# A change to a kernel

A Trainium2 kernel in Tile for eight cores. Each change is traced through the code before it is run; then its result is given, and at the end why.

## The inputs

From the reference program:

~~~python
D_MODEL = 1024
BATCH = 1
SEQ = 256
DEPTH = 2
GRID_W = 64
CTX_LEN = 256
N_MIXERS = 2
D_FF = 4 * D_MODEL
CONV_WIDTH = 31
CONV_DIM = D_MODEL
MLSTM_INNER = 2 * D_MODEL
MLSTM_HEADS = 4
MLSTM_HEAD_DIM = MLSTM_INNER // MLSTM_HEADS
QKV_CONV_WIDTH = 5
CHUNK = 128
N_A = (DEPTH + 1) // 2
N_B = DEPTH // 2
ALPHA = (2 * DEPTH) ** 0.25
BETA = (8 * DEPTH) ** -0.25
LN_EPS = 1e-5
kernel_name = 'hybrid_conformer_mlstm_dit_block'
_drawn_inputs = setup_float32
def setup_float32(seed: int = 0) -> dict:
    key = jax.random.key(0)
    ks = iter(jax.random.split(key, 48))
    def nrm(shape, scale):
        return jax.random.normal(next(ks), shape, jnp.float32) * scale
    D, E, H = D_MODEL, MLSTM_INNER, MLSTM_HEADS
    i_bias = nrm((N_B, 2, H), 0.1)
    f_bias = jnp.linspace(3.0, 6.0, H)[None, None, :] + nrm((N_B, 2, H), 0.1)
    b_gate = jnp.concatenate([i_bias[:, 0], f_bias[:, 0], i_bias[:, 1], f_bias[:, 1]], axis=-1)
    return {
        'x': nrm((BATCH, SEQ, D), 1.0),
        'c': nrm((BATCH, D), 1.0),
        'ctx': nrm((BATCH, CTX_LEN, D), 1.0),
        'c_ctx': nrm((D,), 1.0),
        'ada_w': nrm((DEPTH, D, 6 * D), 0.5 * D ** -0.5),
        'ada_b': nrm((DEPTH, 6 * D), 0.02),
        'ln1_g': 1.0 + nrm((DEPTH, D), 0.05),
        'ln1_b': nrm((DEPTH, D), 0.02),
        'ln2_g': 1.0 + nrm((DEPTH, D), 0.05),
        'ln2_b': nrm((DEPTH, D), 0.02),
        'mlp_w1': nrm((DEPTH, D, D_FF), D ** -0.5),
        'mlp_w2': nrm((DEPTH, D_FF, D), BETA * D_FF ** -0.5),
        'conv_w_pw1': nrm((N_A, D, 2 * CONV_DIM), D ** -0.5),
        'conv_b_pw1': nrm((N_A, 2 * CONV_DIM), 0.02),
        'conv_w_dw': nrm((N_A, CONV_WIDTH, CONV_DIM), CONV_WIDTH ** -0.5),
        'conv_b_dw': nrm((N_A, CONV_DIM), 0.02),
        'conv_ln_g': 1.0 + nrm((N_A, CONV_DIM), 0.05),
        'conv_ln_b': nrm((N_A, CONV_DIM), 0.02),
        'conv_w_pw2': nrm((N_A, CONV_DIM, D), BETA * CONV_DIM ** -0.5),
        'conv_b_pw2': nrm((N_A, D), 0.02),
        'ml_w_up': nrm((N_B, D, 2 * E), D ** -0.5),
        'ml_w_conv': nrm((N_B, QKV_CONV_WIDTH, E), QKV_CONV_WIDTH ** -0.5),
        'ml_b_conv': nrm((N_B, E), 0.02),
        'ml_w_q': nrm((N_B, E, E), E ** -0.5),
        'ml_w_k': nrm((N_B, E, E), E ** -0.5),
        'ml_w_v': nrm((N_B, E, E), E ** -0.5),
        'ml_w_gate': nrm((N_B, 3 * E, 4 * H), (3 * E) ** -0.5),
        'ml_b_gate': b_gate,
        'ml_w_o': nrm((N_B, E, 2 * E), E ** -0.5),
        'ml_b_o': nrm((N_B, 2 * E), 0.02),
        'ml_gn_g': 1.0 + nrm((N_B, E), 0.05),
        'ml_skip': 1.0 + nrm((N_B, E), 0.05),
        'ml_w_down': nrm((N_B, E, D), BETA * E ** -0.5),
    }
def setup_float32(seed=0):
    import zlib
    import numpy as np
    out = dict(_drawn_inputs(seed))
    spreads = {}
    factors = {'ada_b': 3.146,
     'conv_b_pw1': 8.0,
     'conv_b_dw': 8.0,
     'conv_ln_g': 8.0,
     'conv_ln_b': 22.548,
     'conv_b_pw2': 8.0,
     'ml_b_conv': 8.0,
     'ml_b_o': 25.839,
     'ml_gn_g': 28.757,
     'ml_skip': 27.235}
    for name, (base, spread) in spreads.items():
        noise = np.random.default_rng([zlib.crc32(name.encode()), seed]).standard_normal(out[name].shape)
        drawn = base * np.exp(spread * noise) if base else spread * noise
        out[name] = __import__('jax').numpy.asarray(drawn.astype(out[name].dtype))
    for name, factor in factors.items():
        out[name] = (out[name] * factor).astype(out[name].dtype)
    return out
def setup_inputs():
    return {k: jnp.asarray(v).astype(jnp.bfloat16) for k, v in setup_float32(0).items()}
~~~

## The kernel

This version passes the check below. Parts that the changes do not touch are left out, as marked.

~~~python
import ml_dtypes
import numpy as np
from concourse import bass, mybir
from concourse.libnrt import (
    TRN2_NUM_CORES_PER_NODE,
    PhysicalAddress,
    get_dma_mask_from_physical,
    logical_to_physical_core_id,
)
ALL = ("core_a", "core_b", "hbm")
GROUPS = [list(range(8))]
BF = mybir.dt.bfloat16
F32 = mybir.dt.float32
OP = mybir.AluOpType
AF = mybir.ActivationFunctionType
AX = mybir.AxisListType
ALPHA = 4.0 ** 0.25
EPS = 1e-5
T = 32
ADD, MUL, SUB, MAX, MIN = OP.add, OP.mult, OP.subtract, OP.max, OP.min
def input_shard_spec():
    return {
        "c": (None, ALL),
        "c_ctx": (ALL,),
        "ada_w": (None, ALL, None),
        "mlp_w1": (None, None, ALL),
        "mlp_w2": (None, ALL, None),
# ... lines 28 to 38 left out
def kernel(tc, ins, outs):
    with (
        tc.sbuf_pool(name="sb", bufs=1) as sb,
        tc.psum_pool(name="ps", bufs=8) as pp,
    ):
        Kernel(tc, ins, outs, sb, pp).run()
class Kernel:
    def __init__(self, tc, ins, outs, sb, pp):
        self.tc, self.nc, self.ins, self.outs, self.sb, self.pp = tc, tc.nc, ins, outs, sb, pp
        self.flip = 0
        self.gate = None
    def t(self, name, shape, dt=BF, tag=None, bufs=1):
        if tag is None:
            return self.sb.tile(shape, dt, name=name)
        return self.sb.tile(shape, dt, name=name, tag=tag, bufs=bufs)
    def psum(self, dt=F32):
        return self.pp.tile([128, 512 if dt == F32 else 1024], dt, name="ps")
    def load(self, out, in_, eng=None):
        ld = (eng or self.nc.sync).dma_start(out=out, in_=in_)
        if self.gate is not None:
            self.tc.add_manual_dep(
                ld.ins,
                self.gate.ins.name,
                mybir.DependencyInfo(mybir.DependencyClass.Sync, mybir.DependencyReason.DATA),
                reason="bulk load yields the DMA queues to the exchange",
            )
        return ld
    def after_send(self):
        self.gate = self.cc.last_trigger
    def evac(self, out, in_):
        self.flip ^= 1
        if self.flip:
            self.nc.scalar.copy(out=out, in_=in_)
        else:
            self.nc.vector.tensor_copy(out=out, in_=in_)
    def tt(self, out, a, b, op, eng=None):
        (eng or self.nc.vector).tensor_tensor(out=out, in0=a, in1=b, op=op)
    def send(self, out, in_, **pattern):
        sem = self.cc.sems[self.sent]
        self.sent += 1
        inc = self.cc.remote_dma_broadcast_einops(out, in_, remote_sem=sem, **pattern)
        self.cc.wait_inc(sem, inc, acquire=[out])
    def gather(self, out, in_):
        self.send(out, in_, repeat="R p f -> S p R f")
    def a2a(self, out, in_):
        self.send(out, in_, rearrange="R p S f -> S p R f")
    def run(self):
        t = self.t
        self.ar = [t(f"ar{i}", [128, 8, n], F32) for i, n in enumerate((32, 64))] * 2
        self.cr = [t(f"cr{s}", [128, 8, T]) for s in range(2)]
        ug0, ug1 = [t(f"ug0{s}", [128, 8, 256]) for s in range(2)], [t(f"ug1{s}", [128, 8, 256], tag=f"ug1{s}") for s in range(2)]
        prr = [t(f"prr{s}", [128, 8, 256]) for s in range(2)]
        self.ug = [ug0, ug1, [None, ug0[1]]]
        self.prr = [prr, [None, prr[1]], [None, prr[0]]]
        self.og = ug0[0]
        self.xmg = [t(f"xmg{s}", [128, 8, 512]) for s in range(2)]
        self.xcg = [t(f"xcg{s}", [128, 8, 512]) for s in range(2)]
        self.gr = t("gr", [128, 8, 16], F32)
        self.sr = t("sr", [128, 1024])
        self.st7r = t("st7r", [128, 8, 4], F32)
        shared = [*self.ar[0:2], *self.cr, *ug0, *ug1, *prr, *self.xmg, *self.xcg, self.gr, self.sr, self.st7r]
        self.sent = 0
        with self.tc.collective(replica_groups=GROUPS, shared_outs=[b[:] for b in shared], sems=24) as cc:
            self.cc = cc
            E = mybir.EngineType
            with self.tc.manual_schedule(engines={E.PE, E.DVE, E.Activation}):
                self.body()
    def body(self):
        nc, t, ins = self.nc, self.t, self.ins
        V, S, P, PE = nc.vector, nc.scalar, nc.gpsimd, nc.tensor
# ... lines 109 to 113 left out
        sel[0:4] = np.tile(np.eye(4), (1, 32))
# ... lines 115 to 123 left out
        self.load(cv[:, 1:2], ins["c"][0].rearrange("(p o) -> p o", o=1), S)
        awa, awb = [t("awa0", [128, 2048], tag="wd")], [t("awb0", [128, 4096], tag="wq")]
        self.load(awa[0][:], ins["ada_w"][0][:, 0:2048])
        cb = t("cb", [128, 7, 128])
        rA, rB, rC, rL = [t(f"r{n}", [128, 128]) for n in "ABCL"]
        self.load(cb[:].rearrange("p a b -> p (a b)"), ctab[:], S)
        self.load(rA[48:79], ins["conv_w_dw"][0], S)
        self.load(rA[0:48], vec(ins["ada_b"][0:1]), S)
        self.load(rA[81:82], ins["conv_b_dw"][:], S)
        sil = t("sil", [128, 2])
        S.activation(out=sil[:], in_=cv[:], func=AF.Silu)
        ident = cb[:, 0]
        self.ident = ident
        xf = [t(f"xf{s}", [128, 2, 1024], tag="k4", bufs=3) for s in range(2)]
        xsrc = (ins["ctx"][0], ins["x"][0])
        self.load(xf[0][:], xsrc[0].rearrange("(a p) d -> p a d", p=128))
        self.load(rA[79:81], ins["conv_b_pw1"][0].rearrange("(h c) -> h c", h=2)[:, bass.ds(pid * 128, 128)])
        wp1 = t("wp1", [128, 8, 2, 128], tag="wp1")
        def load_wp1(h):
            self.load(wp1[:, :, h], ins["conv_w_pw1"][0].rearrange("(k p) (h c) -> p k h c", p=128, h=2)[:, :, h, bass.ds(pid * 128, 128)])
        load_wp1(1)
        eps = t("eps", [128, 1], F32)
        V.memset(eps[:], EPS)
        self.eps = eps
        self.nh = t("nh", [128, 2], F32)
        V.memset(self.nh[:], -0.5)
        one = t("one", [128, 128])
        V.memset(one[:], 1.0)
        pA, pB, pC, pL = [t(f"p{n}", [128, 128], F32) for n in "ABCL"]
        def params(dst, src, n):
            ps = self.psum(BF)
            PE.transpose(ps[:, 0:n], src[0:n], ident[0:n, 0:n])
            V.tensor_copy(out=dst[:, 0:n], in_=ps[:, 0:n])
        av = [t(f"av{l}", [128, 48, 2], F32) for l in range(2)]
        def ada(l, m0, m1, i):
            n = (m1 - m0) * 2
            ps = self.psum()
            for m in range(m0, m1):
                PE.matmul(ps[:, 2 * (m - m0):2 * (m - m0) + 2], (awa[l][:, m * 128:(m + 1) * 128] if m < 16 else awb[l][:, (m - 16) * 128:(m - 15) * 128]), sil[:], start=True, stop=True)
            snd = t(f"as{i}", [128, n], F32)
            V.tensor_copy(out=snd[:], in_=ps[:, 0:n])
            self.gather(self.ar[i][:], snd[:])
        def ada_sum(l, m0, m1, i):
            o = av[l][:, m0:m1]
            V.tensor_reduce(out=o, in_=self.ar[i][:].rearrange("p r (m c) -> p m c r", c=2), op=ADD, axis=AX.X)
            self.tt(o, o, (pA, pB)[l][:, m0:m1].unsqueeze(2).to_broadcast([128, m1 - m0, 2]), ADD)
        def two(ap):
            return ap.unsqueeze(2).to_broadcast([128, 8, 2])
        ada(0, 0, 16, 0)
        self.after_send()
        load_wp1(0)
        self.load(xf[1][:], xsrc[1].rearrange("(a p) d -> p a d", p=128))
        self.load(awb[0][:], ins["ada_w"][0][:, 2048:6144])
        wp2 = t("wp2", [128, 8, 1024], tag="big")
        vp2 = ins["conv_w_pw2"][0].rearrange("(k p) d -> p k d", p=128)
        self.load(wp2[:, 0:4], vp2[:, 0:4])
        self.load(wp2[:, 4:8], vp2[:, 4:8])
        xo = t("xo", [128, 2, 256])
        for s in range(2):
            self.load(xo[:, s], xsrc[s][bass.ds(pid * T, T), :].rearrange("t (m f) -> (t m) f", m=4))
        for i, n in enumerate(("conv_ln_g", "conv_ln_b", "conv_b_pw2")):
            self.load(rL[8 * i:8 * i + 8], vec(ins[n][:]))
        self.load(rB[0:48], vec(ins["ada_b"][1:2]))
        g4 = t("g4", [4, 8, 256], tag="k4", bufs=3)
        for i, n in enumerate(("ln1_g", "ln1_b", "ln2_g", "ln2_b")):
            self.load(rB[48 + 16 * i:64 + 16 * i], vec(ins[n][:]))
            self.load(g4[:, 2 * i:2 * i + 2], ins[n][:, :].rearrange("l (m f) -> m l f", m=4))
        params(pA, rA, 82)
        dg = t("dg", [128, 31, 128], tag="wv")
        for j in range(31):
            w = pA[:, 48 + j:49 + j]
            if j % 3:
                V.tensor_scalar_mul(out=dg[:, j], in0=ident, scalar1=w)
            else:
                S.activation(out=dg[:, j], in_=ident, func=AF.Copy, scale=w)
        hbg = t("hbg", [128, 1], F32)
        V.tensor_scalar_mul(out=hbg[:], in0=pA[:, 80:81], scalar1=0.5)
        cf = t("cf", [128, 6, 128], F32)
        P.tensor_copy(out=cf[:], in_=cb[:, 0:6])
        self.cf = cf
        def turn(s):
            ps = [self.psum(BF) for _ in range(2)]
            for k in range(8):
                for a in range(2):
                    PE.transpose(ps[k // 4][:, (k % 4) * 256 + a * 128:(k % 4) * 256 + (a + 1) * 128], xf[s][:, a, k * 128:(k + 1) * 128], ident)
            return ps
        sc1 = t("sc1", [128, 8, 2], F32)
        def pw1(s, px):
            u = t(f"u{s}", [128, 8, 256], tag="k4", bufs=3)
            for k in range(8):
                src = px[k // 4][:, (k % 4) * 256:(k % 4 + 1) * 256]
                if k % 2:
                    S.activation(out=u[:, k], in_=src, func=AF.Identity, scale=sc1[:, k, s:s + 1], bias=av[0][:, k, s:s + 1])
                else:
                    V.tensor_scalar(out=u[:, k], in0=src, scalar1=sc1[:, k, s:s + 1], scalar2=av[0][:, k, s:s + 1], op0=MUL, op1=ADD)
            pg, pa = self.psum(), self.psum()
            for h, p_ in ((1, pg), (0, pa)):
                for k in range(8):
                    PE.matmul(p_[:, 0:256], wp1[:, k, h], u[:, k], start=k == 0, stop=k == 7)
                if h:
                    yield
            th = t(f"th{s}", [128, 256], tag="kh", bufs=12)
            S.activation(out=th[:], in_=pg[:, 0:256], func=AF.Tanh, scale=0.5, bias=hbg[:])
            ah = t(f"ah{s}", [128, 256], tag="kh", bufs=12)
            V.tensor_scalar(out=ah[:], in0=pa[:, 0:256], scalar1=pA[:, 79:80], scalar2=0.5, op0=ADD, op1=MUL)
            glu = t(f"glu{s}", [128, 256], tag="kh", bufs=12)
            V.scalar_tensor_tensor(out=glu[:], in0=th[:], scalar=1.0, in1=ah[:], op0=ADD, op1=MUL)
            return glu
        def conv(s, glu):
            rows, L = (1, 256) if s == 0 else (4, 64)
            pc = self.psum()
            ov = pc[:, 0:256].rearrange("p (r l) -> p r l", l=L)
            iv = glu[:].rearrange("p (r l) -> p r l", l=L)
            order = [15] + [j for j in range(31) if j != 15]
            for n_, j in enumerate(order):
                d = j - 15
                a, b = max(0, -d), L - max(0, d)
                PE.matmul(ov[:, :, a:b], dg[:, j], iv[:, :, a + d:b + d], start=n_ == 0, stop=n_ == 30)
                if n_ % 10 == 9:
                    yield
            c_ = t(f"cs{s}", [128, 8, T], tag="kh", bufs=12)
            S.activation(out=c_[:].rearrange("p r t -> p (r t)"), in_=pc[:, 0:256], func=AF.Identity, bias=pA[:, 81:82])
            self.a2a(self.cr[s][:], c_[:])
            self.after_send()
        px0 = turn(0)
        ada_sum(0, 0, 16, 0)
        V.tensor_scalar_add(out=sc1[:], in0=av[0][:, 8:16], scalar1=1.0)
        glu = self.run_gen(pw1(0, px0))
        self.drain(conv(0, glu))
        px1 = turn(1)
        w1, w2 = [], []
        def load_w1(l):
            w1.append(t(f"w1{l}", [128, 8, 512], tag="w1"))
            self.load(w1[l][:], ins["mlp_w1"][l].rearrange("(k p) f -> p k f", p=128))
        def load_w2(l):
            w2.append(t(f"w2{l}", [128, 4, 1024], tag="w2"))
            self.load(w2[l][:], ins["mlp_w2"][l].rearrange("(k p) f -> p k f", p=128))
        load_w1(0)
        def glu1():
            self.glu1 = yield from pw1(1, px1)
        q1 = glu1()
        self.drain(q1, 1)
        gt = t("gt", [128, 8, 256])
        self.gt = gt
        def late_params():
            params(pB, rB, 112)
            for i in range(4):
                ps = self.psum()
                PE.matmul(ps[:], cb[0:4, 6], g4[:, 2 * i:2 * i + 2].rearrange("p a b -> p (a b)"), start=True, stop=True)
                S.copy(out=gt[:, 2 * i:2 * i + 2].rearrange("p a b -> p (a b)"), in_=ps[:])
        sc2 = t("sc2", [128, 8, 2], F32)
        G2, B2, G3, B3, G4, B4 = [t(n, [128, 8, 2], F32) for n in ("G2", "B2", "G3", "B3", "G4", "B4")]
        lnp = lambda base, l: pB[:, base + 8 * l:base + 8 * l + 8]
        g1, b1, g2, b2 = 48, 64, 80, 96
        def fold(G, B, gam, bet, sc, sh):
            V.tensor_scalar_add(out=sc2[:], in0=sc, scalar1=1.0)
            self.tt(G[:], sc2[:], two(gam), MUL)
            self.tt(B[:], sc2[:], two(bet), MUL)
            self.tt(B[:], B[:], sh, ADD)
        gb = t("gb", [128, 8, 2], F32)
        u2, hl = [None, None], [None, None]
        def lnc(s):
            ps = self.psum(BF)
            for i in range(2):
                PE.transpose(ps[:, i * 128:(i + 1) * 128], self.cr[s][:, 4 * i:4 * i + 4].rearrange("p a t -> p (a t)"), ident)
            st = self.stat(f"c{s}")
            hb = t(f"hc{s}", [128, 256], tag="kh", bufs=12)
            V.tensor_scalar(out=hb[:], in0=ps[:, 0:256], scalar1=1.0, scalar2=0.0, op0=MUL, op1=ADD, accum_out=st[:, 0:1])
            sq = t(f"sq{s}", [128, 256], tag="kh", bufs=12)
            S.activation(out=sq[:], in_=ps[:, 0:256], func=AF.Square, accum_out=st[:, 1:2])
            yield
            self.rstd(st, cf[:, 5])
            hn = t(f"hnc{s}", [128, 256], tag="kh", bufs=12)
            V.tensor_scalar(out=hn[:], in0=hb[:], scalar1=st[:, 4:5], scalar2=st[:, 5:6], op0=MUL, op1=ADD)
            yield
            ps = self.psum(BF)
            for i in range(2):
                PE.transpose(ps[:, i * 128:(i + 1) * 128], hn[:, i * 128:(i + 1) * 128], ident)
            f = t(f"fc{s}", [128, 8, T], F32, tag="k1", bufs=8)
            kb = lambda ap: ap.unsqueeze(2).to_broadcast([128, 8, T])
            self.tt(f[:], ps[:, 0:256].rearrange("p (k t) -> p k t", t=T), kb(pL[:, 0:8]), MUL)
            self.tt(f[:], f[:], kb(pL[:, 8:16]), ADD)
            sa = t(f"sa{s}", [128, 8, T], tag="kh", bufs=12)
            S.activation(out=sa[:], in_=f[:], func=AF.Silu)
            yield
            ps = self.psum()
            for m in range(8):
                for k in range(8):
                    PE.matmul(ps[:, m * T:(m + 1) * T], wp2[:, k, m * 128:(m + 1) * 128], sa[:, k], start=k == 0, stop=k == 7)
            if s == 0:
                ada_sum(0, 16, 48, 1)
                self.tt(gb[:], av[0][:, 16:24], two(pL[:, 16:24]), MUL)
            f = t(f"fy{s}", [128, 8, T], F32, tag="k1", bufs=8)
            yb = t(f"yb{s}", [128, 2, T, 4], tag="kh", bufs=12)
            self.tt(f[:], ps[:, 0:256].rearrange("p (k t) -> p k t", t=T), kb(av[0][:, 16:24, s]), MUL)
            self.tt(yb[:].rearrange("p h t m -> p m h t"), f[:].rearrange("p (m h) t -> p m h t", h=2), kb(gb[:, :, s]).rearrange("p (m h) t -> p m h t", h=2), ADD)
            if s == 0:
                fold(G2, B2, lnp(g1, 0), lnp(b1, 0), av[0][:, 32:40], av[0][:, 24:32])
            yield
            ps = self.psum(BF)
            for i in range(2):
                PE.transpose(ps[:, i * 128:(i + 1) * 128], yb[:, i].rearrange("p t m -> p (t m)"), ident)
            hl[s] = yield from self.block(f"a{s}", xo[:, s], ps, G2[:, :, s], B2[:, :, s], self.ug[0][s], 0)
        c0 = lnc(0)
        self.drain(c0, 1)
        self.drain(q1)
        params(pL, rL, 24)
        ada(0, 16, 48, 1)
        self.drain(c0, 1)
        c1 = conv(1, self.glu1)
        self.drain(c1, 1)
        self.drain(c0, 1)
        self.drain(c1, 1)
        late_params()
        self.drain(c0, 1)
        self.drain(c1)
        load_w2(0)
        self.drain(c0, 2)
        c1 = lnc(1)
        self.drain(c1, 1)
        self.drain(c0, 1)
        self.drain(c1, 3)
        self.drain(c0, 1)
        self.drain(c1)
        awa.append(t("awa1", [128, 2048], tag="wd"))
        self.load(awa[1][:], ins["ada_w"][1][:, 0:2048])
        self.load(rC[0:10], ins["ml_w_conv"][0].rearrange("t (j p) -> (t j) p", p=128))
        self.load(rC[10:12], vec(ins["ml_b_conv"][:]))
        wup = t("wup", [128, 8, 2, 256])
        for h in range(2):
            self.load(wup[:, :, h], ins["ml_w_up"][0].rearrange("(k p) (h c) -> p k h c", p=128, h=2)[:, :, h, bass.ds(pid * 256, 256)])
        wv, wk = [t(f"w{n}", [128, 16, 256], tag=f"w{n}") for n in "vk"]
        self.load(wv[:], ins["ml_w_v"][0].rearrange("(k p) c -> p k c", p=128))
        self.drain(self.mlp("m00", self.ug[0][0], w1[0], w2[0], self.prr[0][0], av[0][:, 40:48, 0]))
        self.after_send()
        awb.append(t("awb1", [128, 4096], tag="wq"))
        self.load(awb[1][:], ins["ada_w"][1][:, 2048:6144])
        ada(1, 0, 16, 2)
        ada_sum(1, 0, 16, 2)
        fold(G3, B3, lnp(g2, 0), lnp(b2, 0), av[1][:, 8:16], av[1][:, 0:8])
        params(pC, rC, 12)
        dm = t("dm", [128, 2, 5, 128], tag="dm")
        for j in range(2):
            for a in range(5):
                V.tensor_scalar_mul(out=dm[:, j, a], in0=ident, scalar1=pC[:, a * 2 + j:a * 2 + j + 1])
        def lnb(s):
            ps = yield from self.fold_in(self.prr[0][s])
            hl[s] = yield from self.block(f"b{s}", hl[s][:], ps, G3[:, :, s], B3[:, :, s], self.ug[1][s], 2, keep=s == 1)
        xco = []
        def up(s):
            ps = self.psum()
            for j in range(2):
                for k in range(8):
                    PE.matmul(ps[:, j * 256:(j + 1) * 256], wup[:, k, 0, j * 128:(j + 1) * 128], self.ug[1][s][:, :, k * T:(k + 1) * T], start=k == 0, stop=k == 7)
            xm = t(f"xm{s}", [128, 512])
            for j in range(2):
                self.evac(xm[:, j * 256:(j + 1) * 256], ps[:, j * 256:(j + 1) * 256])
            self.gather(self.xmg[s][:], xm[:])
            pc = self.psum()
            for j in range(2):
                for n_, a in enumerate((2, 0, 1, 3, 4)):
                    d = a - 2
                    lo, hi = max(0, -d), 256 - max(0, d)
                    PE.matmul(pc[:, j * 256 + lo:j * 256 + hi], dm[:, j, a], xm[:, j * 256 + lo + d:j * 256 + hi + d], start=n_ == 0, stop=n_ == 4)
            xc = t(f"xc{s}", [128, 512])
            for j in range(2):
                S.activation(out=xc[:, j * 256:(j + 1) * 256], in_=pc[:, j * 256:(j + 1) * 256], func=AF.Silu, bias=pC[:, 10 + j:11 + j])
            xco.append(xc)
            self.gather(self.xcg[s][:], xc[:])
        m1, l0 = self.mlp("m01", self.ug[0][1], w1[0], w2[0], self.prr[0][1], av[0][:, 40:48, 1]), lnb(0)
        self.drain(m1, 3)
        self.weave(l0, m1)
        self.after_send()
        self.load(wk[:], ins["ml_w_k"][0].rearrange("(k p) c -> p k c", p=128))
        up(0)
        l1 = lnb(1)
        kq = t("kq", [128, 2, 2, 512], tag="ug10")
        vT = t("vT", [128, 2, 512], tag="k2", bufs=4)
        kT, qT = kq[:, 0], kq[:, 1]
        def project(w, src, dst, s):
            ps = self.psum()
            for j in range(2):
                for kk in range(16):
                    PE.matmul(ps[:, j * 256:(j + 1) * 256], w[:, kk, j * 128:(j + 1) * 128], src[s][:, kk // 2, (kk % 2) * 256:(kk % 2) * 256 + 256], start=kk == 0, stop=kk == 15)
                    if kk % 8 == 7 and kk + j < 16:
                        yield
            self.evac(dst[:, :, s * 256:(s + 1) * 256], ps[:].rearrange("p (j t) -> p j t", j=2))
        v0 = project(wv, self.xmg, vT, 0)
        self.drain(l1, 1)
        self.drain(v0, 1)
        self.drain(l1, 1)
        self.weave(v0, l1)
        up(1)
        ha2 = hl[1]
        self.after_send()
        ada(1, 16, 48, 3)
        wq = t("wq", [128, 16, 256], tag="wq")
        self.load(wq[:], ins["ml_w_q"][0].rearrange("(k p) c -> p k c", p=128))
        wg = t("wg", [128, 3, 2, 16])
        for i in range(3):
# ... lines 424 to 444 left out
        ps = self.psum()
# ... lines 446 to 449 left out
        S.activation(out=sz[:], in_=ps[:], func=AF.Silu)
# ... lines 451 to 454 left out
        for dst, src in ((zt, sz), (xt, xco[1])):
# ... lines 456 to 470 left out
        ps = self.psum(BF)
# ... lines 472 to 477 left out
        V.tensor_scalar_mul(out=bg8[:], in0=bg[:], scalar1=0.125)
        ps = self.psum()
# ... lines 480 to 504 left out
        def out_gate():
            for tau in range(2):
                PE.matmul(po[tau][:], one[0:1, :], bo[:], start=True, stop=False)
                for kk in range(16):
                    PE.matmul(po[tau][:], self.xmg[1][:, kk // 2, (kk % 2) * 256 + tau * 128:(kk % 2) * 256 + (tau + 1) * 128], wo[:, kk].rearrange("p d c -> p (d c)"), start=False, stop=kk == 15)
                    if kk % 4 == 3:
                        yield
        y = self.attention(cb, ident, one, pm, Vx, sS, po, out_gate(), mb, Am, Bz)
        self.drain(self.reduce_out(lambda p_, m, k: PE.matmul(p_, wd[:, k, m * 128:(m + 1) * 128], y[:, k], start=k == 0, stop=k == 1), "dn", self.prr[1][1], av[1][:, 16:24, 1]))
        ps = self.run_gen(self.fold_in(self.prr[1][1]))
        h3 = self.run_gen(self.block("d1", ha2[:], ps, G4[:, :, 1], B4[:, :, 1], self.ug[2][1], 1))
        self.drain(self.mlp("m11", self.ug[2][1], w1[1], w2[1], self.prr[2][1], av[1][:, 40:48, 1]))
        ps = self.run_gen(self.fold_in(self.prr[2][1]))
# ... lines 518 to 521 left out
    def drain(self, gen, n=1000):
        for _ in range(n):
            try:
                next(gen)
            except StopIteration:
                return
    def run_gen(self, gen):
        while True:
            try:
                next(gen)
            except StopIteration as stop:
                return stop.value
    def weave(self, *gens):
        gens = list(gens)
        while gens:
            for g in list(gens):
                try:
                    next(g)
                except StopIteration:
                    gens.remove(g)
    def stat(self, name):
        return self.t(f"st_{name}", [128, 12], F32, tag="st", bufs=4)
    def rstd(self, st, blk):
        nc = self.nc
        V = nc.vector
        ps = self.psum()
        nc.tensor.matmul(ps[:, 0:2], blk, st[:, 0:2], start=True, stop=True)
        r, nm, nv, v = [st[:, i:i + 1] for i in (4, 5, 6, 7)]
        V.tensor_scalar(out=nv, in0=ps[:, 0:1], scalar1=ps[:, 0:1], scalar2=ps[:, 1:2], op0=MUL, op1=SUB)
        V.scalar_tensor_tensor(out=v, in0=nv, scalar=0.0, in1=self.eps[:], op0=MIN, op1=SUB, reverse1=True)
        nc.gpsimd.tensor_tensor(out=r, in0=v, in1=self.nh[:, 0:1], op=OP.pow)
        V.tensor_scalar(out=nm, in0=ps[:, 0:1], scalar1=r, scalar2=-1.0, op0=MUL, op1=MUL)
    def block(self, name, base, ps, G, B, ug, gi, keep=True):
        nc, t = self.nc, self.t
        V, S, P, PE = nc.vector, nc.scalar, nc.gpsimd, nc.tensor
        l, gi = (gi % 2, gi) if gi < 2 else (gi - 2, gi)
        gam, bet = (self.gt[:, l], self.gt[:, 2 + l]) if gi < 2 else (self.gt[:, 4 + l], self.gt[:, 6 + l])
        h = t(f"h_{name}", [128, 256], F32, tag="k1", bufs=8)
        st = self.stat(name)
        V.scalar_tensor_tensor(out=h[:], in0=base, scalar=ALPHA, in1=ps[:, 0:256], op0=MUL, op1=ADD, accum_out=st[:, 0:1])
        sq = t(f"q_{name}", [128, 256], tag="kh", bufs=12)
        S.activation(out=sq[:], in_=h[:], func=AF.Square, accum_out=st[:, 1:2])
        yield
        self.rstd(st, self.cf[:, 4])
        r, nm = st[:, 4:5], st[:, 5:6]
        if ug is None:
            hf = t(f"hf_{name}", [128, 256], F32, tag="k1", bufs=8)
            V.tensor_scalar(out=hf[:], in0=h[:], scalar1=r, scalar2=nm, op0=MUL, op1=ADD)
            self.tt(hf[:], hf[:], gam, MUL)
            ob = t(f"ob_{name}", [128, 256])
            self.tt(ob[:], hf[:], bet, ADD)
            self.gather(self.og[:], ob[:])
            return None
        hn = t(f"hn_{name}", [128, 256], tag="kh", bufs=12)
        V.tensor_scalar(out=hn[:], in0=h[:], scalar1=r, scalar2=nm, op0=MUL, op1=ADD)
        yield
        pt = self.psum(BF)
        for i in range(2):
            PE.transpose(pt[:, i * 128:(i + 1) * 128], hn[:, i * 128:(i + 1) * 128], self.ident)
        u = t(f"u_{name}", [128, 8, T], tag="u", bufs=3)
        f = t(f"uf_{name}", [128, 8, T], F32, tag="k1", bufs=8)
        kv = lambda ap: ap.unsqueeze(2).to_broadcast([128, 8, T]).rearrange("p (m h) t -> p m h t", h=2)
        fv = f[:].rearrange("p (m h) t -> p m h t", h=2)
        self.tt(fv, pt[:, 0:256].rearrange("p (h t m) -> p m h t", h=2, m=4), kv(G), MUL)
        self.tt(u[:].rearrange("p (m h) t -> p m h t", h=2), fv, kv(B), ADD)
        self.gather(ug[:], u[:].rearrange("p k t -> p (k t)"))
        self.after_send()
        if not keep:
            return None
        yield
        hl = t(f"hl_{name}", [128, 256], F32, tag="ha", bufs=3)
        S.activation(out=hl[:], in_=h[:], func=AF.Identity, scale=r, bias=nm)
        P.tensor_tensor(out=hl[:], in0=hl[:], in1=gam, op=MUL)
        P.tensor_tensor(out=hl[:], in0=hl[:], in1=bet, op=ADD)
        return hl
    def mlp(self, name, ug, w1, w2, prr, gate):
        nc, t = self.nc, self.t
        hid = t(f"hid_{name}", [128, 4, 256], tag="k2", bufs=4)
        for f in range(4):
            if f % 2 == 0:
                ps = self.psum()
            p_ = ps[:, (f % 2) * 256:(f % 2) * 256 + 256]
            for k in range(8):
                nc.tensor.matmul(p_, w1[:, k, f * 128:(f + 1) * 128], ug[:, :, k * T:(k + 1) * T], start=k == 0, stop=k == 7)
            rl = t(f"rl_{name}{f}", [128, 256], tag="kh", bufs=12)
            nc.scalar.activation(out=rl[:], in_=p_, func=AF.Relu)
            self.tt(hid[:, f], rl[:], rl[:], MUL)
            yield
        yield from self.reduce_out(lambda p_, m, k: nc.tensor.matmul(p_, w2[:, k, m * 128:(m + 1) * 128], hid[:, k], start=k == 0, stop=k == 3), name, prr, gate, 4)
    def reduce_out(self, mm, name, prr, gate, nk=2):
        prs = self.t(f"prs_{name}", [128, 8, 2, T, 4], tag="k4", bufs=3)
        for mp in range(4):
            ps = self.psum()
            for c in range(2):
                m = mp * 2 + c
                for k in range(nk):
                    mm(ps[:, c * 256:(c + 1) * 256], m, k)
                dst, src = prs[:, :, m % 2, :, m // 2], ps[:, c * 256:(c + 1) * 256].rearrange("p (r t) -> p r t", t=T)
                if c:
                    self.nc.scalar.activation(out=dst, in_=src, func=AF.Copy, scale=gate[:, m:m + 1])
                else:
                    self.nc.vector.tensor_scalar_mul(out=dst, in0=src, scalar1=gate[:, m:m + 1])
            if mp < 3:
                yield
        self.a2a(prr[:], prs[:].rearrange("p r h t m -> p r (h t m)"))
    def fold_in(self, prr):
        ps = self.psum()
        for i in range(2):
            for r in range(8):
                self.nc.tensor.matmul(ps[:, i * 128:(i + 1) * 128], prr[:, r, i * 128:(i + 1) * 128], self.ident, start=r == 0, stop=r == 7)
        return ps
        yield
    def pair_send(self, dst, src):
        tc, cc = self.tc, self.cc
        sem = cc.sems[self.sent]
        self.sent += 1
        inc = None
        for arm in tc.SwitchCoreId([mybir.EngineType.Pool], n=TRN2_NUM_CORES_PER_NODE):
            me = arm.logical % 8
            peer = arm.logical - me + (me ^ 1)
# ... lines 642 to 646 left out
            inc = n
            cc.remote_dma(dst[:], src[:], remote_sem=sem, pid=pa.pnc, routing_id=pa.rid, dma_engine_mask=mask)
        cc.wait_inc(sem, inc, acquire=[dst[:]])
    def attention(self, cb, ident, one, pm, Vx, sS, po, og, mb, Am, Bz):
        nc, t = self.nc, self.t
        V, S, P, PE = nc.vector, nc.scalar, nc.gpsimd, nc.tensor
# ... lines 653 to 661 left out
        G = t("G", [128, 4, 4], F32)
        V.tensor_reduce(out=G[:].rearrange("p a b -> p (a b)"), in_=self.gr[:].rearrange("p r f -> p f r"), op=ADD, axis=AX.X)
# ... lines 664 to 667 left out
        V.scalar_tensor_tensor(out=ab[:], in0=gf, scalar=-1.0, in1=gf, op0=MUL, op1=MIN)
        S.activation(out=ab[:], in_=ab[:], func=AF.Exp)
        S.activation(out=ab[:], in_=ab[:], func=AF.Ln, bias=1.0)
        V.scalar_tensor_tensor(out=lf[:], in0=gf, scalar=0.0, in1=ab[:], op0=MIN, op1=SUB)
        ex = t("ex", [128, 4, 2], F32)
        V.memset(ex[:], 0.0)
        V.tensor_copy(out=ex[:, 1, 0:1], in_=lf[:, 0, 0:1])
        V.tensor_copy(out=ex[:, 0, 1:2], in_=lf[:, 1, 1:2])
        self.tt(ex[:, 2], lf[:, 0], lf[:, 1], ADD)
        self.tt(ex[:, 3, 0:1], ex[:, 2, 0:1], lf[:, 2, 0:1], ADD)
        V.tensor_copy(out=ex[:, 3, 1:2], in_=ex[:, 2, 1:2])
# ... lines 679 to 686 left out
        V.tensor_copy(out=Fc[:].rearrange("p a b -> p (a b)"), in_=pf[:, 0:8])
# ... lines 688 to 690 left out
        V.tensor_scalar_add(out=Bs[:], in0=Bc[:], scalar1=float(np.log(512.0 ** -0.5)))
        lsc = t("lsc", [128, 1], F32)
        V.memset(lsc[:], float(np.log(512.0 ** -0.5)))
        self.drain(og, 1)
        mx = t("mx", [128, 2, 512], F32, tag="wp1")
        Sb = t("Sb", [128, 1024], tag="k2", bufs=4)
        pb = []
        for d in range(2):
            p_ = self.psum()
            for i, tau in enumerate((0, 1, 2, 3) if d == 0 else (1, 0, 3, 2)):
                PE.matmul(p_[:, i * 128:(i + 1) * 128], Bc[:, d, tau:tau + 1].to_broadcast([128, 128]), idf if d == 0 else jf, start=True, stop=True)
            V.tensor_tensor_scan(out=mx[:, d], data0=p_[:], data1=zer[:].to_broadcast([128, 512]), initial=0.0, op0=MAX, op1=MAX)
            if d == 0:
                for half in range(2):
                    self.tt(Sb[:, half * 512:(half + 1) * 512], sS[:, half * 512:(half + 1) * 512], self.sr[:, half * 512:(half + 1) * 512], ADD)
        Mx = [mx[:, 0, 256:512], mx[:, 1, 511:255:-1]]
        self.drain(og, 1)
        Ws, e4 = [], []
        m4 = t("m4", [128, 2, 2], F32)
        for d in range(2):
            pt_ = [t(f"P{d}{i}", [128, 2, 256], tag="k1", bufs=8) for i in range(2)]
            W = t(f"W{d}", [128, 4, 256], tag="k2", bufs=4)
            M = Mx[d]
# ... lines 714 to 719 left out
            for kap in (0, 1):
                S.activation(out=pt_[0][:, kap], in_=M, func=AF.Exp, scale=-1.0, bias=Bs[:, d, kap:kap + 1])
            for kap in (2, 3):
                q0 = (kap - 2) * 128
                S.activation(out=pt_[1][:, kap - 2, q0:q0 + 128], in_=dia[kap][:], func=AF.Exp, scale=-1.0, bias=lsc[:])
            kf, q0 = (2, 128) if d == 0 else (3, 0)
            S.activation(out=pt_[1][:, kf - 2, q0:q0 + 128], in_=M[:, q0:q0 + 128], func=AF.Exp, scale=-1.0, bias=Bs[:, d, kf:kf + 1])
            self.tt(W[:, 0:2].rearrange("p a b -> p (a b)"), Sb[:, 0:512], pt_[0][:].rearrange("p a b -> p (a b)"), MUL)
            self.tt(W[:, kf], Sb[:, kf * 256:(kf + 1) * 256], pt_[1][:, kf - 2], MUL)
            ko = 5 - kf
            qo = (ko - 2) * 128
            self.tt(W[:, ko, qo:qo + 128], Sb[:, ko * 256 + qo:ko * 256 + qo + 128], pt_[1][:, ko - 2, qo:qo + 128], MUL)
            Ws.append(W)
            if d:
                mrow = t("mrow", [1, 256], F32, tag="k1", bufs=8)
                V.tensor_copy(out=mrow[:], in_=mx[0:1, 1, 511:255:-1])
            pm4 = self.psum()
            for tau in range(2):
                row = mx[0:1, 0, 256 + tau * 128:384 + tau * 128] if d == 0 else mrow[:, tau * 128:(tau + 1) * 128]
                PE.matmul(pm4[:, tau:tau + 1], row, onef[0:1, 0:1], start=True, stop=True)
            self.tt(m4[:, d], pm4[:, 0:2], Fc[:, d, 2:4], ADD)
            self.drain(og, 1)
        self.drain(og)
        S.activation(out=m4[:], in_=m4[:], func=AF.Exp, scale=-1.0, bias=ln2[:])
        S.preload_act_table_set("exp_and_others")
        ot = t("ot", [128, 2, 512], tag="dm")
        for tau in range(2):
            S.activation(out=ot[:, tau], in_=po[tau][:], func=AF.Tanh, scale=0.5)
            V.tensor_scalar_add(out=ot[:, tau], in0=ot[:, tau], scalar1=1.0)
        den = t("den", [128, 2, 2], F32)
        hp = [t(f"hp{tau}", [128, 2, 256], tag="k1", bufs=8) for tau in range(2)]
        hs = t("hs", [128, 2, 256], tag="k1", bufs=8)
        s7c = t("s7c", [128, 2, 2], F32)
        for d in range(2):
            nums = []
            for tau in range(2):
                ks = [0, 1, 2, 3] if tau == 1 - d else [0, 1, 2 + tau]
                ps = self.psum()
                for i, kap in enumerate(ks):
                    PE.matmul(ps[:, 0:257], Ws[d][:, kap, tau * 128:(tau + 1) * 128], Vx[:, kap, 0:257], start=i == 0, stop=i == len(ks) - 1)
                nums.append(ps)
                V.tensor_scalar(out=den[:, d, tau:tau + 1], in0=ps[:, 256:257], scalar1=-1.0, scalar2=ps[:, 256:257], op0=MUL, op1=MAX)
            self.tt(den[:, d], den[:, d], m4[:, d], MAX)
            V.reciprocal(out=den[:, d], in_=den[:, d])
            for tau in range(2):
                S.activation(out=hp[tau][:, d], in_=nums[tau][:, 0:256], func=AF.Copy, scale=den[:, d, tau:tau + 1])
                self.tt(hp[tau][:, d], hp[tau][:, d], ot[:, tau, d * 256:(d + 1) * 256], MUL)
        sq = t("hsq", [128, 256], tag="kh", bufs=12)
        for tau in range(2):
            V.scalar_tensor_tensor(out=hs[:, tau], in0=hp[tau][:, 0], scalar=1.0, in1=hp[tau][:, 1], op0=MUL, op1=ADD, accum_out=s7c[:, 0, tau:tau + 1])
            S.activation(out=sq[:], in_=hs[:, tau], func=AF.Square, accum_out=s7c[:, 1, tau:tau + 1])
        s7 = t("s7", [128, 8, 4], F32)
        self.tt(s7[:], s7c[:].rearrange("p a b -> p (a b)").unsqueeze(1).to_broadcast([128, 8, 4]), pm[:].unsqueeze(2).to_broadcast([128, 8, 4]), MUL)
        self.a2a(self.st7r[:], s7[:])
        tot = t("tot", [128, 4], F32)
        V.tensor_reduce(out=tot[:], in_=self.st7r[:].rearrange("p r f -> p f r"), op=ADD, axis=AX.X)
        V.tensor_scalar_mul(out=tot[:], in0=tot[:], scalar1=1.0 / 512)
# ... lines 777 to 781 left out
        V.scalar_tensor_tensor(out=m2[:], in0=m2[:], scalar=0.0, in1=self.eps[:].to_broadcast([128, 2]), op0=MIN, op1=SUB, reverse1=True)
        P.tensor_tensor(out=rr[:, 0:2], in0=m2[:], in1=self.nh[:], op=OP.pow)
        V.scalar_tensor_tensor(out=rr[:, 2:4], in0=mu, scalar=-1.0, in1=rr[:, 0:2], op0=MUL, op1=MUL)
        y1 = t("y1", [128, 2, 256], tag="k1", bufs=8)
        y = t("y", [128, 2, 256], tag="k1", bufs=8)
        ps = self.psum(BF)
# ... lines 788 to 796 left out
        V.tensor_copy(out=y[:].rearrange("p j t -> p (j t)"), in_=ps[:, 0:512])
        return y
~~~

## The check

Each version is built for the chip and then run in the instruction-level simulator with its race detector on. The run must end, and the outputs must be finite and agree with the reference within bounds. A version can fail by a data race, a semaphore race, a deadlock, NaN or inf, wrong values, a read of memory that it has not written, or a refusal by the build. The simulator fills memory that was never written with NaN and refuses most reads of bytes that still belong to an earlier tile. Tile gives a tile its slot at its first write; tiles of one tag take their slots in the order in which the code first writes them, while other ready work may be reordered; a deadlock over slots is found when the kernel is built.

## Change 1, to the kernel above

~~~diff
--- before.py
+++ after.py
@@ -58,13 +58,13 @@
         if self.gate is not None:
             self.tc.add_manual_dep(
                 ld.ins,
-                self.gate.ins.name,
+                self.gate.name,
                 mybir.DependencyInfo(mybir.DependencyClass.Sync, mybir.DependencyReason.DATA),
                 reason="bulk load yields the DMA queues to the exchange",
             )
         return ld
     def after_send(self):
-        self.gate = self.cc.last_trigger
+        self.gate = self.last_src
     def evac(self, out, in_):
         self.flip ^= 1
         if self.flip:
@@ -74,6 +74,8 @@
     def tt(self, out, a, b, op, eng=None):
         (eng or self.nc.vector).tensor_tensor(out=out, in0=a, in1=b, op=op)
     def send(self, out, in_, **pattern):
+        E = mybir.EngineType
+        self.last_src = next(i for i in reversed(self.nc.cur_bb.bb.instructions) if i.engine in (E.DVE, E.Activation))
         sem = self.cc.sems[self.sent]
         self.sent += 1
         inc = self.cc.remote_dma_broadcast_einops(out, in_, remote_sem=sem, **pattern)
@@ -141,7 +143,6 @@
         wp1 = t("wp1", [128, 8, 2, 128], tag="wp1")
         def load_wp1(h):
             self.load(wp1[:, :, h], ins["conv_w_pw1"][0].rearrange("(k p) (h c) -> p k h c", p=128, h=2)[:, :, h, bass.ds(pid * 128, 128)])
-        load_wp1(1)
         eps = t("eps", [128, 1], F32)
         V.memset(eps[:], EPS)
         self.eps = eps
@@ -171,6 +172,7 @@
             return ap.unsqueeze(2).to_broadcast([128, 8, 2])
         ada(0, 0, 16, 0)
         self.after_send()
+        load_wp1(1)
         load_wp1(0)
         self.load(xf[1][:], xsrc[1].rearrange("(a p) d -> p a d", p=128))
         self.load(awb[0][:], ins["ada_w"][0][:, 2048:6144])
@@ -190,12 +192,16 @@
             self.load(g4[:, 2 * i:2 * i + 2], ins[n][:, :].rearrange("l (m f) -> m l f", m=4))
         params(pA, rA, 82)
         dg = t("dg", [128, 31, 128], tag="wv")
-        for j in range(31):
-            w = pA[:, 48 + j:49 + j]
-            if j % 3:
-                V.tensor_scalar_mul(out=dg[:, j], in0=ident, scalar1=w)
-            else:
-                S.activation(out=dg[:, j], in_=ident, func=AF.Copy, scale=w)
+        order = [15] + [j for j in range(31) if j != 15]
+        def build_dg(n0, n1):
+            for n_ in range(n0, n1):
+                j = order[n_]
+                w = pA[:, 48 + j:49 + j]
+                if n_ % 3:
+                    V.tensor_scalar_mul(out=dg[:, j], in0=ident, scalar1=w)
+                else:
+                    S.activation(out=dg[:, j], in_=ident, func=AF.Copy, scale=w)
+        build_dg(0, 12)
         hbg = t("hbg", [128, 1], F32)
         V.tensor_scalar_mul(out=hbg[:], in0=pA[:, 80:81], scalar1=0.5)
         cf = t("cf", [128, 6, 128], F32)
@@ -216,12 +222,17 @@
                     S.activation(out=u[:, k], in_=src, func=AF.Identity, scale=sc1[:, k, s:s + 1], bias=av[0][:, k, s:s + 1])
                 else:
                     V.tensor_scalar(out=u[:, k], in0=src, scalar1=sc1[:, k, s:s + 1], scalar2=av[0][:, k, s:s + 1], op0=MUL, op1=ADD)
+            yield
+            if s == 0:
+                build_dg(12, 22)
             pg, pa = self.psum(), self.psum()
             for h, p_ in ((1, pg), (0, pa)):
                 for k in range(8):
                     PE.matmul(p_[:, 0:256], wp1[:, k, h], u[:, k], start=k == 0, stop=k == 7)
                 if h:
                     yield
+            if s == 0:
+                build_dg(22, 31)
             th = t(f"th{s}", [128, 256], tag="kh", bufs=12)
             S.activation(out=th[:], in_=pg[:, 0:256], func=AF.Tanh, scale=0.5, bias=hbg[:])
             ah = t(f"ah{s}", [128, 256], tag="kh", bufs=12)
@@ -234,7 +245,6 @@
             pc = self.psum()
             ov = pc[:, 0:256].rearrange("p (r l) -> p r l", l=L)
             iv = glu[:].rearrange("p (r l) -> p r l", l=L)
-            order = [15] + [j for j in range(31) if j != 15]
             for n_, j in enumerate(order):
                 d = j - 15
                 a, b = max(0, -d), L - max(0, d)
@@ -249,8 +259,14 @@
         ada_sum(0, 0, 16, 0)
         V.tensor_scalar_add(out=sc1[:], in0=av[0][:, 8:16], scalar1=1.0)
         glu = self.run_gen(pw1(0, px0))
-        self.drain(conv(0, glu))
+        k0 = conv(0, glu)
+        self.drain(k0, 1)
         px1 = turn(1)
+        def glu1():
+            self.glu1 = yield from pw1(1, px1)
+        q1 = glu1()
+        self.drain(q1, 1)
+        self.drain(k0)
         w1, w2 = [], []
         def load_w1(l):
             w1.append(t(f"w1{l}", [128, 8, 512], tag="w1"))
@@ -259,14 +275,10 @@
             w2.append(t(f"w2{l}", [128, 4, 1024], tag="w2"))
             self.load(w2[l][:], ins["mlp_w2"][l].rearrange("(k p) f -> p k f", p=128))
         load_w1(0)
-        def glu1():
-            self.glu1 = yield from pw1(1, px1)
-        q1 = glu1()
         self.drain(q1, 1)
         gt = t("gt", [128, 8, 256])
         self.gt = gt
         def late_params():
-            params(pB, rB, 112)
             for i in range(4):
                 ps = self.psum()
                 PE.matmul(ps[:], cb[0:4, 6], g4[:, 2 * i:2 * i + 2].rearrange("p a b -> p (a b)"), start=True, stop=True)
@@ -328,13 +340,13 @@
         self.drain(c0, 1)
         self.drain(q1)
         params(pL, rL, 24)
+        self.drain(c0, 1)
         ada(0, 16, 48, 1)
-        self.drain(c0, 1)
         c1 = conv(1, self.glu1)
         self.drain(c1, 1)
         self.drain(c0, 1)
         self.drain(c1, 1)
-        late_params()
+        params(pB, rB, 112)
         self.drain(c0, 1)
         self.drain(c1)
         load_w2(0)
@@ -342,30 +354,41 @@
         c1 = lnc(1)
         self.drain(c1, 1)
         self.drain(c0, 1)
-        self.drain(c1, 3)
-        self.drain(c0, 1)
-        self.drain(c1)
         awa.append(t("awa1", [128, 2048], tag="wd"))
         self.load(awa[1][:], ins["ada_w"][1][:, 0:2048])
         self.load(rC[0:10], ins["ml_w_conv"][0].rearrange("t (j p) -> (t j) p", p=128))
         self.load(rC[10:12], vec(ins["ml_b_conv"][:]))
+        self.drain(c1, 3)
+        late_params()
+        self.drain(c0)
+        m0 = self.mlp("m00", self.ug[0][0], w1[0], w2[0], self.prr[0][0], av[0][:, 40:48, 0])
+        self.drain(m0, 1)
+        self.drain(c1, 1)
+        self.drain(m0, 1)
+        self.drain(c1, 1)
+        self.drain(m0, 2)
+        self.drain(c1, 1)
+        self.drain(m0, 1)
+        self.drain(c1)
         wup = t("wup", [128, 8, 2, 256])
         for h in range(2):
             self.load(wup[:, :, h], ins["ml_w_up"][0].rearrange("(k p) (h c) -> p k h c", p=128, h=2)[:, :, h, bass.ds(pid * 256, 256)])
         wv, wk = [t(f"w{n}", [128, 16, 256], tag=f"w{n}") for n in "vk"]
         self.load(wv[:], ins["ml_w_v"][0].rearrange("(k p) c -> p k c", p=128))
-        self.drain(self.mlp("m00", self.ug[0][0], w1[0], w2[0], self.prr[0][0], av[0][:, 40:48, 0]))
-        self.after_send()
-        awb.append(t("awb1", [128, 4096], tag="wq"))
-        self.load(awb[1][:], ins["ada_w"][1][:, 2048:6144])
         ada(1, 0, 16, 2)
-        ada_sum(1, 0, 16, 2)
-        fold(G3, B3, lnp(g2, 0), lnp(b2, 0), av[1][:, 8:16], av[1][:, 0:8])
         params(pC, rC, 12)
         dm = t("dm", [128, 2, 5, 128], tag="dm")
         for j in range(2):
             for a in range(5):
-                V.tensor_scalar_mul(out=dm[:, j, a], in0=ident, scalar1=pC[:, a * 2 + j:a * 2 + j + 1])
+                w = pC[:, a * 2 + j:a * 2 + j + 1]
+                if a % 2:
+                    V.tensor_scalar_mul(out=dm[:, j, a], in0=ident, scalar1=w)
+                else:
+                    S.activation(out=dm[:, j, a], in_=ident, func=AF.Copy, scale=w)
+        self.drain(m0)
+        self.after_send()
+        awb.append(t("awb1", [128, 4096], tag="wq"))
+        self.load(awb[1][:], ins["ada_w"][1][:, 2048:6144])
         def lnb(s):
             ps = yield from self.fold_in(self.prr[0][s])
             hl[s] = yield from self.block(f"b{s}", hl[s][:], ps, G3[:, :, s], B3[:, :, s], self.ug[1][s], 2, keep=s == 1)
@@ -391,8 +414,17 @@
             xco.append(xc)
             self.gather(self.xcg[s][:], xc[:])
         m1, l0 = self.mlp("m01", self.ug[0][1], w1[0], w2[0], self.prr[0][1], av[0][:, 40:48, 1]), lnb(0)
-        self.drain(m1, 3)
-        self.weave(l0, m1)
+        self.drain(m1, 1)
+        ada_sum(1, 0, 16, 2)
+        fold(G3, B3, lnp(g2, 0), lnp(b2, 0), av[1][:, 8:16], av[1][:, 0:8])
+        self.drain(m1, 2)
+        self.drain(l0, 1)
+        self.drain(m1, 1)
+        self.drain(l0, 1)
+        self.drain(m1, 2)
+        self.drain(l0, 1)
+        self.drain(m1)
+        self.drain(l0)
         self.after_send()
         self.load(wk[:], ins["ml_w_k"][0].rearrange("(k p) c -> p k c", p=128))
         up(0)
@@ -598,9 +630,7 @@
         nc, t = self.nc, self.t
         hid = t(f"hid_{name}", [128, 4, 256], tag="k2", bufs=4)
         for f in range(4):
-            if f % 2 == 0:
-                ps = self.psum()
-            p_ = ps[:, (f % 2) * 256:(f % 2) * 256 + 256]
+            p_ = self.psum()[:, 0:256]
             for k in range(8):
                 nc.tensor.matmul(p_, w1[:, k, f * 128:(f + 1) * 128], ug[:, :, k * T:(k + 1) * T], start=k == 0, stop=k == 7)
             rl = t(f"rl_{name}{f}", [128, 256], tag="kh", bufs=12)
@@ -611,12 +641,12 @@
     def reduce_out(self, mm, name, prr, gate, nk=2):
         prs = self.t(f"prs_{name}", [128, 8, 2, T, 4], tag="k4", bufs=3)
         for mp in range(4):
-            ps = self.psum()
             for c in range(2):
                 m = mp * 2 + c
+                ps = self.psum()
                 for k in range(nk):
-                    mm(ps[:, c * 256:(c + 1) * 256], m, k)
-                dst, src = prs[:, :, m % 2, :, m // 2], ps[:, c * 256:(c + 1) * 256].rearrange("p (r t) -> p r t", t=T)
+                    mm(ps[:, 0:256], m, k)
+                dst, src = prs[:, :, m % 2, :, m // 2], ps[:, 0:256].rearrange("p (r t) -> p r t", t=T)
                 if c:
                     self.nc.scalar.activation(out=dst, in_=src, func=AF.Copy, scale=gate[:, m:m + 1])
                 else:
@@ -730,6 +760,9 @@
             qo = (ko - 2) * 128
             self.tt(W[:, ko, qo:qo + 128], Sb[:, ko * 256 + qo:ko * 256 + qo + 128], pt_[1][:, ko - 2, qo:qo + 128], MUL)
             Ws.append(W)
+            self.drain(og, 1)
+        self.drain(og)
+        for d in range(2):
             if d:
                 mrow = t("mrow", [1, 256], F32, tag="k1", bufs=8)
                 V.tensor_copy(out=mrow[:], in_=mx[0:1, 1, 511:255:-1])
@@ -738,8 +771,6 @@
                 row = mx[0:1, 0, 256 + tau * 128:384 + tau * 128] if d == 0 else mrow[:, tau * 128:(tau + 1) * 128]
                 PE.matmul(pm4[:, tau:tau + 1], row, onef[0:1, 0:1], start=True, stop=True)
             self.tt(m4[:, d], pm4[:, 0:2], Fc[:, d, 2:4], ADD)
-            self.drain(og, 1)
-        self.drain(og)
         S.activation(out=m4[:], in_=m4[:], func=AF.Exp, scale=-1.0, bias=ln2[:])
         S.preload_act_table_set("exp_and_others")
         ot = t("ot", [128, 2, 512], tag="dm")
~~~

### Trace

1. The diff, hunk by hunk.
 - `load`/`after_send`/`send`: the gate becomes `self.last_src`, the newest DVE or Activation instruction in `nc.cur_bb` when a send is traced.
 - `load_wp1(1)` moves behind the first gate (tag `wp1`).
 - `dg` is built in three parts, `build_dg(0, 12)`, `(12, 22)` and `(22, 31)`, in the order of `order` (tag `wv`).
 - `pw1` gains a yield after the `u` writes; `conv` loses its own `order`.
 - `conv(0)` is split round `turn(1)` and the first part of `pw1(1)` (`k4`, PSUM).
 - `params(pB, rB, 112)` leaves `late_params`; `late_params` moves later (`g4`, `gt`). `ada(0, 16, 48, 1)` moves behind one more step of `c0`.
 - `m0` is woven with `c1`; `ada(1, 0, 16, 2)` precedes the end of `m0`; `dm` is built partly on Activation; `awb1` is appended later.
 - `ada_sum(1, ...)` and `fold(G3...)` move into the `m1`/`l0` weave.
 - `mlp` and `reduce_out` take one PSUM tile per 256-column group.
 - `attention`: both `W` tiles and the rest of `og` come before the `pm4` loop.

2. The gate. Before the first send, `self.gate is None`, so `.name` is not touched. `ada(0, 0, 16, 0)` traces `V.tensor_copy(out=snd[:], ...)`, and then `send` finds it as `last_src`. The conv send finds the activation into `c_`; the block send finds the `tt` into `u`; `reduce_out` finds its last `activation` (m = 7, c = 1). Could a load wait on something that needs that load? Each gate is an instruction traced before the gated load, and it needs only earlier program. No cycle forms.

3. Did the old trigger gate protect memory? The destinations of gated loads are local weight tiles: `wd`, `wq`, `w1`, `w2`, `wk`, `xf`, `g4` and others. A load into a reused slot still has the tile release of the old readers. The `k4` tag also holds the sent `prs`, but `xf` and `g4` are its only loaded tiles and come before any `prs`. The gate's own reason string says it yields queues, and these uses agree.

4. Could `next(...)` find nothing? `pair_send` opens `SwitchCoreId`, which may change the block. The `st7r` send has its DVE write of `s7` directly in front, and the later sends have `prs` or `u` writes in front. The place of the `gr` send against the pair send is left out, so nothing rests on it.

5. `wp1` and `dg`. Both halves of `wp1` are loaded right after the first gate, and the first reader is `PE.matmul(p_[:, 0:256], wp1[:, k, h], ...)` in `pw1(0)`. For `dg`, the first trip is `order[0]` = 15, a middle trip is `order[12]` = 11, and the last is `order[30]` = 30. The ranges 0-11, 12-21 and 22-30 make 31. The second and third parts run inside `pw1(0, px0)`, which `run_gen` finishes before `conv(0, glu)` is made. `pA` is written by `params(pA, rA, 82)` before `build_dg(0, 12)`. `conv` reads `order` from the body, defined before the call.

6. `k4`, three slots of 4096 bytes. `u0` needs `xf0`, finished by `turn(0)`. `u1` needs `xf1`, whose last reader is `turn(1)`, now called just before `q1`. Even under strict rotation, `prs_m00` needs `g4`, whose last reader is `late_params`. Is that still earlier? `late_params()` stands before `m0` is created, so yes.

7. Steps of `c0 = lnc(0)`. Its yields are: 1 after `sq`, 2 after `hn`, 3 after `sa`, 4 after `fold`, 5 after the block's square, 6 after `hn`, 7 after the gather. Calls reach 1; 2 (before `ada`); 3; 4 (after `params(pB)`); 5 and 6; 7; then the end.
 Step 4 needs `ar[1]`, sent by `ada(0, 16, 48, 1)` just before, and `pL`, `pA` and `pB`, all written. `awb0` was loaded long before. `gt` is used only past yield 7, by `in1=gam` and `in1=bet`. That is `self.drain(c0)`, directly after `late_params()`. The read meets written bytes.

8. Steps of `c1 = lnc(1)`. One call, then three, reach yield 4; three single calls reach 5, 6 and 7; `drain(c1)` finishes `hl_a1`. `gb`, `G2` and `B2` come from `c0`'s step 4. `st` has four slots: `c0`, `a0`, `c1`, `a1`, then `b0` takes the first, last read in `hnc0`. Both `hl` entries are set before `lnb` reads them.

9. `kh`, twelve slots. The order is `th0 ah0 glu0 cs0 hc0 sq0 th1 ah1 glu1 hnc0 sa0 yb0 cs1 q_a0 hn_a0 hc1 sq1 hnc1 sa1 yb1 rl0 q_a1 rl1 hn_a1 rl2 rl3`. Under strict rotation, tile 13 replaces `th0`; 15 replaces `glu0`, read by the finished `conv(0)`; 16 replaces `cs0`, whose send is traced before `lnc(0)`; 21 replaces `glu1`, read by `conv(1)`; 25 replaces `cs1`, sent long before. No old tile has a reader traced later than its replacement. `k1` with eight slots: `h_a0` is tile 3, and tile 11 comes after `hl_a0`.

10. PSUM, eight banks. `pc` stays open during `turn(1)` (two banks), and those two are emptied by the `u1` writes before `k0` resumes. Later `pg1` waits over one transpose bank of `lnc(0)`. `late_params` uses four short ones. `conv(1)` holds one while `lnc(0)` takes single banks. In `mlp` each group is emptied by Relu, and in `reduce_out` by its copy. Would a `start=True` in the new layout clear an open group? Each group owns a bank, and the Trainium skill's page on PSUM says that clearing is per bank and quadrants, so the interleaved groups stay apart.

11. `ada(1, 0, 16, 2)` writes `ar[2]`, which is `ar[0]`. Can a peer still be reading the first contents? A peer's `cr` send depends on `c_`, `glu`, `u` and so on its `ada_sum(0, 0, 16, 0)`. The local DVE copy into `snd` follows the `lnc` work that acquired `cr` from all peers. The overwrite is ordered. `ada` with m from 0 to 15 reads only `awa[1]`, already loaded; `awb[1]` is appended before `ada(1, 16, 48, 3)`. Semaphores follow `self.sent` in trace order, equal on all cores, one each.

12. `m0` and the `m1`/`l0` weave. `m0` calls: f0, f1, f2 and f3, mp 0, then the remainder with the `prr[0][0]` send, before `lnb(0)` starts. For `m1`: f0; then `ada_sum(1)` and `fold` write `G3`/`B3`; f1 and f2; then `l0` step 1 reads `prr[0][0]` and takes `G3`. `l0` ends at its third call, because `keep` is false. The final `self.drain(l0)` meets a finished generator and returns. `up(0)` then reads `ug[1][0]`, already sent.

13. `dm`. Indices 1 and 3 stay on DVE; 0, 2 and 4 go to Activation as Copy with a `[128, 1]` fp32 scale, the operand form the Trainium skill's ScalarE page gives. `pC` is written by `params(pC, rC, 12)` above it, and `rC` was loaded behind the block gate.

14. `attention`. `mrow` is still first written after `P10` and `P11`, so the `k1` order is the same. `og` has eight yields: four before, two in the first loop, the rest in `self.drain(og)`. `po` is read only after that. `mx` and `Fc` outlive the second loop, and `pm4` is read in its own trip. Lines here are partly left out, but the moved operands are all printed.

15. Weighing. No printed line gives a stale read, a slot cycle or an unordered overwrite. The riskiest new access is the delayed read of `gt` by `hl_a0`, closed by `late_params()` directly before `self.drain(c0)`. Next is the reuse of `ar[0]`, closed by the `cr` exchange. The residual doubt is the search through `nc.cur_bb` near the left-out sends. The forecast is a pass.

Verdict before the run: it passes the check (chance of passing: 83 in 100).

### Result

The version passed the check.

## Why change 1 passed

A near version read memory that it had not written, or went out of bounds:

~~~text
concourse.bass_interp.WorkerFailure: Worker process crashed during simulation: 1 (exit code 1), 2 (exit code 1), 3 (exit code 1), 5 (exit code 1), 7 (exit code 1)
Worker 1 raised RuntimeError: Attempt to read data for sbuf tensor gt_372 (id: 59) accessed memory that's uninitialized
(The other workers' errors are in this exception's `raised`, and on stderr.)
~~~

From that version to this one:

~~~diff
--- before.py
+++ after.py
@@ -359,8 +359,7 @@
         self.load(rC[0:10], ins["ml_w_conv"][0].rearrange("t (j p) -> (t j) p", p=128))
         self.load(rC[10:12], vec(ins["ml_b_conv"][:]))
-        self.drain(c1, 2)
-        self.drain(c0, 1)
-        self.drain(c1, 1)
+        self.drain(c1, 3)
         late_params()
+        self.drain(c0)
         m0 = self.mlp("m00", self.ug[0][0], w1[0], w2[0], self.prr[0][0], av[0][:, 40:48, 0])
         self.drain(m0, 1)
~~~

The change could most easily have broken at the first read of `gt`. Only `late_params` writes that buffer. Its first readers are the Pool multiply with `in1=gam` and the add with `in1=bet` at the end of `block`, after its third yield.

The change moves `late_params()` behind `self.drain(c1, 3)`. By then `c0` has been advanced through 1, 1, 1, 1, 2 and 1 calls and stands at its seventh yield, just before those Pool instructions. `self.drain(c0)` comes only after `late_params()`, so all four `S.copy` writes are traced first and the reads depend on them. `c1` also reaches its `hl` after them.

The near version placed `self.drain(c0, 1)` between `self.drain(c1, 2)` and `self.drain(c1, 1)`, above `late_params()`. That eighth call ran the tail of `block`, and its run reported that `gt_372` was uninitialized. The message names the buffer; the reader is likely the `in1=gam` multiply.

The deciding rule is that Tile can order a read only after a write traced before it. The code gives the trace order, and the message confirms the bad read. In the kernel before the change, `late_params()` stood above `self.drain(c0, 2)`.

The trace in hindsight. The forecast was right. Step 7 decided it, and step 15 named the same read as the riskiest: seven yields of `c0`, with `gt` used only past the seventh. The call counts in steps 7, 8 and 12 recount correctly.

Step 4 has one false phrase: "the later sends have `prs` or `u` writes in front". The last gather, `self.gather(self.og[:], ob[:])`, has the `ob` write in front, which is also DVE, so the search still finds an instruction.

Step 4's open point on the `gr` send and step 14's count of `og` rest partly on left-out lines. The pass settles that no `next` search failed and that the slots could be built; it settles nothing about the chip.

To carry over. When a change moves a writer among resumable generators, count each `drain` call against the yields and check that the writer is traced before the call that runs the first read.
